# A change to a kernel

A Trainium2 kernel in raw Bass. Each change is traced through the code before it is run; then its result is given, and at the end why.

## The inputs

From the reference program:

~~~python
D_MODEL = 1024
BATCH = 1
SEQ = 256
DEPTH = 2
GRID_W = 64
CTX_LEN = 256
NORM_EPS = 1e-6
RW_HEAD_DIM = 64
RW_DIM = D_MODEL // 2
RW_HEADS = RW_DIM // RW_HEAD_DIM
RW_LORA_W = 32
RW_LORA_A = 32
RW_LORA_G = 96
RW_GN_EPS = 64e-5
RW_COLS = 3 * RW_DIM + 2 * RW_LORA_W + 2 * RW_LORA_A + RW_LORA_G
RW_SPLITS = (RW_DIM, 2 * RW_DIM, 3 * RW_DIM, 3 * RW_DIM + 2 * RW_LORA_W, 3 * RW_DIM + 2 * RW_LORA_W + 2 * RW_LORA_A)
MB_HEAD_DIM = 64
MB_DIM = D_MODEL // 2
MB_HEADS = MB_DIM // MB_HEAD_DIM
MB_GROUPS = 2
MB_STATE = 128
MB_CONV = 5
MB_CHUNK = 128
MB_XBC = MB_DIM + 2 * MB_GROUPS * MB_STATE
MB_COLS = MB_DIM + MB_XBC + 2 * MB_HEADS
MB_SPLITS = (MB_DIM, MB_DIM + MB_XBC)
MIX_IN = RW_COLS + MB_COLS
MIX_OUT = RW_DIM + MB_DIM
NA_HEAD_DIM = 64
NA_HEADS = D_MODEL // NA_HEAD_DIM
NA_KH = 8
NA_KW = 16
NA_QB = 16
NA_KB = 32
D_FF = 2816
N_EXPERTS = 8
TOP_K = 2
CONV_WIDTH = 3
D_CONV = 512
N_DIFF_HEADS = 4
DIFF_QK_DIM = 64
DIFF_V_DIM = 128
N_FOURIER_GROUPS = 8
def setup_inputs(seed=0):
    out = dict(first_inputs(seed))
    for name, value in second_inputs(seed + 1).items():
        if name != "x":
            out[name + "_2"] = value
    return out
def setup_inputs(seed=0):
    import zlib
    import numpy as np
    out = dict(_drawn_inputs(seed))
    spreads = {}
    factors = {'rw_w_up': 5.039,
     'rw_k_k': 2.896,
     'rw_k_a': 2.956,
     'rw_gn_w': 5.097,
     'rw_gn_b': 19.76,
     'mb_conv_b': 4.258,
     'mb_d': 4.603,
     'mb_norm_w': 2.811,
     'na_rpb': 27.257,
     'moe_router_b': 17.977,
     'ctx_2': 3.707,
     'ada_b_2': 5.807,
     'lambda_qk_2': 8.0,
     'subln_g_2': 8.0}
    for name, (base, spread) in spreads.items():
        noise = np.random.default_rng([zlib.crc32(name.encode()), seed]).standard_normal(out[name].shape)
        drawn = base * np.exp(spread * noise) if base else spread * noise
        out[name] = jnp.asarray(drawn.astype(out[name].dtype))
    for name, factor in factors.items():
        out[name] = (out[name] * factor).astype(out[name].dtype)
    return out
~~~

## The kernel

This version passes the check below. Parts that the changes do not touch are left out, as marked.

~~~python
import math
from contextlib import ExitStack
import numpy as np
import concourse.bass as bass
from concourse import mybir
F32 = mybir.dt.float32
ALU = mybir.AluOpType
ACT = mybir.ActivationFunctionType
AX = mybir.AxisListType
P = 128
D = 1024
KT = D // P
TC = 256
TL = 256
T = TC + TL
NCH = T // P
CTX, LAT = slice(0, TC), slice(TC, T)
# ... lines 18 to 50 left out
def pairs_of(g):
    return [n for n, group in enumerate(GROUP_OF) if group == g]
# ... lines 53 to 69 left out
CONSTS = [("ident", 128), ("mean", 128), ("head", 128), ("upper", 128), ("upper_in", 128),
# ... lines 71 to 73 left out
          ("first", 64), ("ones", 128), ("count", 128), ("heads", 128), ("one", 64)]
# ... lines 75 to 83 left out
def constants():
# ... lines 85 to 88 left out
    c["mean"] = np.full((P, P), 1.0 / D)
    c["ones"] = np.ones((P, P))
# ... lines 91 to 107 left out
    norm = 1 / math.sqrt(TL * P)
    c["dft_c"] = (norm * np.cos(ang)).reshape(2, P, TL).transpose(1, 0, 2).reshape(P, 512)
    c["dft_s"] = (-norm * np.sin(ang)).reshape(2, P, TL).transpose(1, 0, 2).reshape(P, 512)
    half = 16
# ... lines 112 to 173 left out
    def did(self, engine, *names):
        self.count[engine] = self.count.get(engine, 0) + 1
        for name in names:
            assert (engine, name) not in self.values, (engine, name)
            self.values[engine, name] = self.count[engine]
        return 1
    def at(self, engine, name):
        return 1 if self.known is None else self.known[engine, name]
# ... lines 182 to 188 left out
def build(nc, w, out, counts, stop="end"):
    did, at, now = counts.did, counts.at, counts.now
    PE, AC, VE, GP = "tensor", "scalar", "vector", "gpsimd"
    PEM, ACM, VEM = "tensor, experts", "scalar, experts", "vector, experts"
    slots, first = plan_slots(w)
    with ExitStack() as ctx:
        def sb(name, cols, *shape):
            t = ctx.enter_context(nc.sbuf_tensor(name, [P, cols], F32))
            return t[:, :]
        def sem(name):
            return ctx.enter_context(nc.semaphore(name))
# ... lines 200 to 211 left out
        hT, aT, mix = (cut(t, 0, KT, T) for t in (h_t, a_t, mix_t))
# ... lines 213 to 219 left out
        bank = [ctx.enter_context(nc.psum_tensor(f"bank{b}", [P, 512], F32))[:, :] for b in range(8)]
        def const(name, width=128):
            return consts[:, CO[name]:CO[name] + width]
# ... lines 223 to 234 left out
        pe_done, act_done, vec_done = sem("pe_done"), sem("act_done"), sem("vec_done")
# ... lines 236 to 241 left out
        block_info = ctx.enter_context(nc.sbuf_tensor("block_info", [1, 16], mybir.dt.int32))[:, :]
# ... lines 243 to 336 left out
        ac_ = cut(arena, 0, GROUPS_OF, 256)
        hid = cut(arena, 768, 2, GROUPS_OF, PART)
        gT = cut(arena, 2880, 2, GROUPS_OF, PART)
        yp, pgt = cut(arena, 5184, GROUPS_OF, 256), cut(arena, 5952, GROUPS_OF, 256)
        pm, pgw = cut(arena, 6720, 2, CAP), cut(arena, 6912, GROUPS_OF, 2, P)
        sgm = [cut(arena, 7680 + PART * i, PART) for i in range(2)]
        atok = cut(arena, 8384, 2, D)
        m_slots = [ring_t[:, MCOLS * i:MCOLS * i + MCOLS] for i in range(12)]
        m_slots += [arena[:, 13056 + MCOLS * i:13056 + MCOLS * i + MCOLS] for i in range(2)]
        UP_BANKS = ((0, 1, 2, 3, 4, 5), (6, 7, 0, 1, 2, 3))
        Y_BANKS = (6, 7, 5)
        lg, gates, ge, rank, chosen = (cut(small, 16 * i, 2, NE) for i in range(5))
        cmp_, cm2 = cut(small, 80, 2, NE, NE), cut(small, 208, 2, NE, NE)
        mx, sm = small[:, 336:338], small[:, 338:340]
        place = cut(small, 340, 2, NE)
        over, order = small[:, 356:372], small[:, 372:388]
        posb, gateb = cut(small, 388, 2, 14), cut(small, 416, 2, 14)
        which, w_pick, info = cut(small, 444, EXTRA, 16), cut(small, 524, EXTRA, 16), small[:, 604:620]
        place_past = cut(small, 620, 2, 2, NE)
        gb = cut(arena, 0, 4, TL)
        gc = cut(arena, 1024, 4, TL)
        vp = cut(arena, 2048, 4, TL + 2)
        q2, k2 = cut(arena, 3080, 4, TL), cut(arena, 4104, 4, T)
        v2 = cut(arena, 6152, NCH, 512)
        p2 = cut(arena, 8200, 2, 2, T)
        pt2 = cut(arena, 10248, 2, NCH, P)
        o2 = cut(arena, 11272, 8, P)
        DIFF_UNITS = [(hd, qt) for hd in range(4) for qt in range(2)]
        neg2, sum2, rec2 = (cut(small, 300 + 16 * i, 8, 2) for i in range(3))
        ratio2, ss2, scale2 = (small[:, 348 + 8 * i:356 + 8 * i] for i in range(3))
        rt = cut(arena, 12296, 2, TL)
        pd = cut(arena, 12808, 2, T)
        lamv = small[:, 0:8]
        lprod = cut(small, 16, 4, 64)
        G2 = cut(arena, 0, F2T, TL)
        fab = cut(arena, 0, 2, KT, 256)
        MODULATED = {0: (0, 0, 0), 1: (0, 0, 3), 2: (0, 1, 0), 3: (0, 1, 3), 5: (1, 0, 0),
                     7: (1, 0, 3), 9: (1, 1, 0), 11: (1, 1, 3), 13: (1, 0, 0)}
        GS = {0: 0, 1: 1, 2: 2, 3: 3, 5: 4, 7: 5, 9: 6, 11: 7, 13: 4}
        AFFINE = {6: 0, 8: 8, 10: 16, 12: 24}
        CENTRED = {st: hT if st == 13 else aT for st in (5, 6, 7, 8, 9, 10, 11, 12, 13)}
        SQUARES = {st: aT if st in (0, 1, 2, 4) else mix for st in range(14)}
        SUM_BANK = {st: {4: 4, 13: 3}.get(st, 0) for st in range(14)}
        partial = tmpB[:, TL:T]
        RAW = {7: 0, 11: 1}
        raw = a_t.rearrange("p (k t) -> p k t", k=KT)[:, :, 0:TL + 4]
        centred = hT[:, :, CTX]
        raw_row, wide_row = cut(arena, 8200, 5, TL), cut(arena, 14848, 2, TL)
        relu_row = cut(arena, 15360, 2, TL)
        weights_of = cut(arena, 13840, F2T, 4)
        moment = cut(arena, 14080, 2, KT, 32)
        token_row = cut(arena, 14592, TL)
        bias_c, bias_sq = arena[:, 14000:14008], arena[:, 14008:14016]
        bias_sum, bias_ms = arena[:, 14016:14017], arena[:, 14017:14018]
        tok = cut(arena, 14020, 10, 2)
        picks, token_sum = cut(arena, 14040, 3, 2), cut(arena, 14046, 2, 4)
        RAW_BANKS = (4, 5, 6, 7, 2, 3)
        R_, R2_, NRE_, A_, NAM_ = range(5)
        RESIDUALS = {6: "out2", 8: ("mlp", 0), 10: "fourier", 12: ("mlp", 1)}
        block = ctx.enter_context(nc.Block())
        @block.sync
        def _(sy):
            ada_src = w["w_ada"][0].rearrange("(k p) n -> p k n", p=P)
            sy.dma_start(cols, w["cols"]).then_inc(cols_in, 16)
            sy.dma_start(hT[:, :, CTX], w["ctxT"].rearrange("(k p) n -> p k n", p=P)).then_inc(h_in, 16)
            sy.dma_start(hT[:, :, LAT], w["xT"].rearrange("(k p) n -> p k n", p=P)).then_inc(h_in, 16)
            sy.dma_start(consts[:, 0:EARLY], w["consts"][:, 0:EARLY]).then_inc(consts_in, 16)
            for k in range(KT):
                sy.dma_start(ada_first[k], ada_src[:, k, 0:ADA_COLS]).then_inc(ada_in[k], 16)
            def ada_pair_in(u):
                if u:
                    sy.wait_ge(pe_done, at(PE, ("ada pair", u - 1)))
                else:
                    sy.wait_ge(vec_done, at(VE, ("norm", 0, KT - 1)))
                k, n0 = 2 * (u % 4), ADA_COLS * (1 + u // 4)
                sy.dma_start(ada_pair, ada_src[:, k:k + 2, n0:n0 + ADA_COLS]).then_inc(ada_more, 16)
            def load(s):
                old = s - RING
                if old < 0:
                    sy.wait_ge(pe_done, at(PE, ("ada", 3 if s < 2 else KT - 1)))
                else:
                    sy.wait_ge(pe_done, at(PE, ("slot", old)))
                sy.dma_start(slot(s), slots[s][2]).then_inc(w_full[s % RING], 16)
            def chunk_in(i):
                n, half = i // 2, i % 2
                b, layer = LATER[n // ADA]
                if i >= CHUNKS:
                    sy.wait_ge(vec_done, at(VE, ("chunk", i - CHUNKS)))
# ... lines 425 to 436 left out
            while s < len(slots):
# ... lines 438 to 458 left out
                if s == first["ffn"]:
                    sy.wait_ge(pe_done, at(PE, ("y", 15)))
                    for sl, name in ((CTX, "ctxT"), (LAT, "xT")):
                        sy.dma_start(hT[:, :, sl], w[name].rearrange("(k p) n -> p k n", p=P)
# ... lines 463 to 504 left out
                        expert = sy.value_load(block_info[0:1, bass.ds(e, 1)], min_val=0,
                                               max_val=NE - 1)
                        block_in(e, expert)
                    sy.wait_ge(pe_moe, blocks * per + per)
                load(s)
                if s == first["qkv"] + 11:
                    sy.wait_ge(vec_done, at(VE, ("norm", 2, KT - 1)))
                    sy.dma_start(hT[:, :, CTX], w["ctx2T"].rearrange("(k p) n -> p k n", p=P)
                                 ).then_inc(ctx2_in, 16)
                s += 1
            for k in range(0, KT, 2):
                sy.wait_ge(act_done, at(AC, ("norm", 12, k + 1, 1)))
                sy.dma_start(out.rearrange("(k p) n -> p k n", p=P)[:, k:k + 2, :], hT[:, k:k + 2, LAT]
                             ).then_inc(stored, 16)
            sy.wait_ge(stored, 4 * 16)
        @block.tensor
        def _(pe):
            mm = nc.tensor.matmul
            def full(s):
                pe.wait_ge(w_full[s % RING], filled(s))
                return slot(s)
            def add_tile(name, st, k, tile, b):
                i = mm(bank[b][:, 0:tile.shape[-1]], const("mean"), tile, start=(k == 0), stop=(k == KT - 1))
                if k == KT - 1:
                    i.then_inc(pe_done, did(PE, (name, st)))
            def square_in(st, sl, k):
                pe.wait_ge(act_done, at(AC, ("square", st, k)))
                add_tile("norm sum", st, k, SQUARES[st][:, k, sl], SUM_BANK[st])
            def two_in(name, st, acc, last, b):
                pe.wait_ge(pool_done, at(GP, (name, st)))
                n = acc.shape[-1]
                mm(bank[b][:, 0:n], const("mean"), acc, start=True, stop=False)
                if name == "norm sum":
                    pe.wait_ge(act_done, at(AC, ("square", st, KT - 1)))
                else:
                    pe.wait_ge(vec_done, at(VE, (RESIDUALS[st], KT - 1)))
                mm(bank[b][:, 0:n], const("mean"), last, start=False, stop=True
                   ).then_inc(pe_done, did(PE, (name, st)))
            def squares_two(st, sl):
                two_in("norm sum", st, SQUARES[st][:, 0, sl], SQUARES[st][:, KT - 1, sl], SUM_BANK[st])
            def residual_means(st):
                two_in("norm mean", st, partial, hT[:, KT - 1, LAT], 1)
# ... lines 547 to 552 stand in the diff
                    add_tile("norm mean", st, k, hT[:, k, LAT], 1)
            def keep_busy(n):
                for _ in range(n):
                    mm(bank[7][:, 0:256], ident, const("cs128", 256), start=True, stop=True,
                       skip_group_check=True)
            def normed(st, k):
                pe.wait_ge(act_done, at(AC, ("norm", st, k, 1)))
            def product(name, s0, n_slots, rhs, sl, banks, before, of=None, then=None):
                n = sl.stop - sl.start
                j = 0
                for s in range(s0, s0 + n_slots):
                    ws = full(s)
                    for t in range(2):
                        b = banks[j % len(banks)]
                        if j >= len(banks):
                            before(j - len(banks))
                        for k in range(KT):
                            if j == 0 and of is not None:
                                normed(of, k)
                            i = mm(bank[b][:, 0:n], ws[:, k, t * P:t * P + P], rhs[:, k, sl],
                                   start=(k == 0), stop=(k == KT - 1))
                        marks = [(name, j)] + ([("slot", s)] if t else [])
                        i.then_inc(pe_done, did(PE, *marks))
                        if then is not None and j:
                            then(j - 1)
                        j += 1
                if then is not None:
                    then(j - 1)
            def ada_tiles(k, ws, first_k, last_k):
                for t in range(4):
                    i = mm(bank[7][32 * t:32 * t + 2, :], csil[:, 0, k, :], ws[:, 512 * t:512 * t + 512],
                           start=first_k, stop=last_k, skip_group_check=True)
                return i
            def ada_turned(r):
                pe.wait_ge(act_done, at(AC, ("ada rows", r)))
                pick = ident[0:98, :].rearrange("p (t c) -> p t c", c=32)[:, :, 0:2]
                for q in range(4):
                    i = mm(bank[6][:, 8 * q:8 * q + 8], ada_rows[:, q * P:q * P + P], pick,
                           start=True, stop=True, skip_group_check=True)
                i.then_inc(pe_done, did(PE, ("ada turned", r)))
            def ada_pair_tiles(u):
# ... lines 594 to 601 left out
            squares_in(0, slice(0, T))
# ... lines 603 to 610 left out
            for c in range(NCH):
                for k in range(KT):
                    if c == 0:
                        normed(0, k)
# ... lines 615 to 826 left out
            def grown(name, u, p, by, i, halves=(0,)):
                t_ = half_of(TD, i, p, 0)
                for half in halves:
# ... lines 830 to 981 left out
            for j in range(FT):
                for i_, kind in enumerate(("ffn1", "ffn3")):
# ... lines 984 to 988 left out
                    for k in range(KT):
                        if j == 0 and i_ == 0:
                            normed(1, k)
# ... lines 992 to 1079 left out
            pe.wait_ge(pool_done, at(GP, ("norm mean", 13)))
            mm(bank[2][:, 0:TC], const("mean"), tmpB[:, CTX], start=True, stop=True
               ).then_inc(pe_done, did(PE, ("norm mean", 13)))
# ... lines 1083 to 1091 left out
            mm(bank[7][:, 0:8], const("ones"), const("count", 8), start=True, stop=True
# ... lines 1093 to 1095 left out
            for c in range(2):
                for k in range(KT):
                    if c == 0:
                        normed(3, k)
# ... lines 1100 to 1113 left out
            mm(bank[6][:, 8:16], const("ones"), chosen[:, 0, :], start=False, stop=True,
               skip_group_check=True)
            for c in range(2):
                i = mm(bank[6][:, 16:24], const("ones"), chosen[:, c, :], start=(c == 0),
# ... lines 1118 to 1173 left out
                        if k < KT - 1:
                            i.then_inc(pe_moe, mark(PEM, ("up", p, k)))
                for n, (p, c) in enumerate(DOWN):
                    ws = landed(32 + n)
                    for g in range(GROUPS_OF):
                        if n == 0 and g == 0:
                            of_vec(("gT", 0, 2))
                            of_vec(("hid", 1, 0))
                        if c == 0 and p == 1:
                            of_vec(("gT", 1, g))
                        for q in range(4):
                            i = mm(bank[Y_BANKS[g]][32 * q:32 * q + 32, 0:256],
                                   gT[:, p, g, 32 * c:32 * c + 32],
                                   ws[:, 256 * q:256 * q + 256], start=(n == 0),
                                   stop=(n == len(DOWN) - 1), skip_group_check=True)
                    i.then_inc(pe_moe, mark(PEM, ("down", n)))
                    if n == 7:
                        of_vec(("hid", 1, 2))
                        of_act_last(("y", 2))
                        outputs_back().then_inc(pe_moe, mark(PEM, "back"))
                    if n == 14:
                        of_vec(("h", KT - 1))
                        of_vec("Pg")
                        for g in range(GROUPS_OF):
                            for c in range(2):
                                i = nc.tensor.transpose(bank[1 + g // 2][:, 256 * (g % 2) + c * P:
                                                                         256 * (g % 2) + c * P + P],
                                                        pgw[:, g, c, :], ident)
                        i.then_inc(pe_moe, mark(PEM, "gates turned"))
                    if n == 16:
                        of_vec("P")
                        gather().then_inc(pe_moe, mark(PEM, "gather"))
            def marked(engine, *names):
                return 1
            for e in range(NE - 1):
                expert_block(e, marked)
            pe.wait_ge(vec_done, at(VE, "blocks"))
            blocks = pe.value_load(block_info[0:1, 13:14], min_val=NE, max_val=NE + EXTRA)
            with pe.Fori(NE - 1, blocks) as e:
                expert_block(e, did)
            counts.values[PEM, ("per", "moe")] = counts.count[PEM] - per
# ... lines 1215 to 1221 stand in the diff
                for k in range(KT):
                    i = mm(bank[6 + j // 2][:, o:o + 256], ws[:, k, j % 2 * P:j % 2 * P + P], aT[:, k, CTX],
# ... lines 1224 to 1245 stand in the diff
                    pe.wait_ge(vec_done, at(VE, ("rope", n - 2)))
                pe.wait_ge(act_done, at(AC, ("k2", n) if n < 4 else ("in2", n + 4)))
                mm(bank[6 + n % 2][:, 0:TL], const("turn"), src, start=True, stop=True
                   ).then_inc(pe_done, did(PE, ("turn", n)))
            for j in range(4):
                s = first["kv2"] + j // 2
                ws = full(s)
                if j >= 2:
                    pe.wait_ge(act_done, at(AC, ("k2", j - 2)))
                for k in range(KT):
                    if j == 0:
                        normed(5, k)
                    i = mm(bank[2 + j % 2][:, 0:TL], ws[:, k, j % 2 * P:j % 2 * P + P], aT[:, k, LAT],
                           start=(k == 0), stop=(k == KT - 1))
                i.then_inc(pe_done, did(PE, ("k2", j), *([("slot", s)] if j % 2 else [])))
            for n in range(4):
                half, c = n // 2, 2 + n % 2
                s = first["kv2"] + 2 + half
                ws = full(s)
                pe.wait_ge(act_done, at(AC, ("v2 ctx", n) if n < 2 else ("v2", n - 2)))
                for k in range(KT):
                    i = mm(bank[5 - n % 2][:, 0:256], aT[:, k, c * P:c * P + P], ws[:, k, :],
                           start=(k == 0), stop=(k == KT - 1))
                i.then_inc(pe_done, did(PE, ("v2", n), *([("slot", s)] if c == 3 else [])))
                turn(n)
            pe.wait_ge(act_done, at(AC, ("k2", 3)))
            product("in2", first["in2"], 8, aT, LAT, [2, 3],
                    lambda j: pe.wait_ge(act_done, at(AC, ("in2", j))),
                    then=lambda j: turn(j - 4) if 8 <= j < 12 else None)
            pe.wait_ge(act_done, at(AC, ("in2", 15)))
            pe.wait_ge(vec_done, at(VE, ("rope", 7)))
            def scores2(w_):
                hd, qt = DIFF_UNITS[w_]
                for cp in range(2):
                    hp = slice(64 * cp, 64 * cp + 64)
                    if w_ >= 2:
                        pe.wait_ge(act_done, at(AC, ("exp2", w_ - 2, cp)))
                    i = mm(bank[2 * (w_ % 2) + cp], q2[hp, hd, qt * P:qt * P + P], k2[hp, hd, :],
                           start=True, stop=True)
                i.then_inc(pe_done, did(PE, ("s2", w_)))
            def weights_turned2(w_):
# ... lines 1287 to 1290 left out
            def values2(w_):
# ... lines 1292 to 1296 left out
                for m in range(NCH):
                    i = mm(bank[6 + w_ % 2][:, o:o + P], pt2[:, w_ % 2, m, :], v2[:, m, hd * P:hd * P + P],
# ... lines 1299 to 1315 left out
            def outwards(name, s0, st, rhs):
                mm(bank[1][:, 0:KT], const("mean"), col("ln_b_2", AFFINE[st], KT), start=True, stop=True
                   ).then_inc(pe_done, did(PE, ("bias mean", st)))
                def bias_square(j):
                    if j == 1:
                        pe.wait_ge(vec_done, at(VE, ("bias sq", st)))
                        mm(bank[1][:, KT:2 * KT], const("mean"), bias_sq, start=True, stop=True
# ... lines 1323 to 1337 left out
            def token_sums(post):
                for part, of in enumerate((lambda k: centred[:, k, :], lambda k: mix[:, k, LAT])):
                    for k in range(KT):
                        if part:
                            pe.wait_ge(act_done, at(AC, ("square", post, k)))
# ... lines 1343 to 1364 left out
            def mlp(i, st):
# ... lines 1366 to 1390 left out
                squares_in(st + 1, LAT)
# ... lines 1392 to 1394 left out
            mean_after(9, 8)
            squares_in(9, LAT)
            keep_busy(7)
            n = 0
            for c in range(2):
                for g in range(0, KT, 2):
                    if n >= 2:
                        pe.wait_ge(act_done, at(AC, ("fab", n - 2)))
                    for m in range(2):
                        if c == 0:
                            normed(9, g + m)
                        i = mm(bank[2 + n % 2][:, 256 * m:256 * m + 256],
                               aT[:, g + m, TC + c * P:TC + c * P + P], const("cs128", 256),
                               start=True, stop=True, skip_group_check=True)
                    i.then_inc(pe_done, did(PE, ("fab", n)))
                    n += 1
            pe.wait_ge(act_done, at(AC, ("fab", 7)))
            dft = (cut(const("dft_c", 512), 0, 2, TL), cut(const("dft_s", 512), 0, 2, TL))
            for g in range(KT):
                if g >= 2:
                    pe.wait_ge(act_done, at(AC, ("fm", g - 2)))
                for c in range(2):
                    for part in range(2):
                        i = mm(bank[4 + g % 2][:, 0:TL], fab[:, c, g, part * P:part * P + P],
                               dft[part][:, c, :], start=(c + part == 0), stop=(c + part == 2))
                i.then_inc(pe_done, did(PE, ("fm", g)))
            pe.wait_ge(act_done, at(AC, ("fm", KT - 1)))
            outwards("fourier", first["fourier"], 10, mix)
            mlp(1, 11)
        @block.scalar
        def _(ac):
            act = nc.scalar.activation
            def square(st, sl, k):
                src = CENTRED[st] if st in CENTRED else hT
                act(SQUARES[st][:, k, sl], src[:, k, sl], ACT.Square
                    ).then_inc(act_done, did(AC, ("square", st, k)))
            def squares_after(st, sl, name):
                for k in range(KT):
                    ac.wait_ge(vec_done, at(VE, (name, k)))
                    square(st, sl, k)
            def root(st, sl):
                n = sl.stop - sl.start
                ac.wait_ge(vec_done, at(VE, ("var", st)))
                act(tmpB[:, 0:n], tmpA[:, 0:n], ACT.Sqrt).then_inc(act_done, did(AC, ("sqrt", st)))
            def centred_squares(st, sl):
# ... lines 1440 to 1445 stand in the diff
                    ac.wait_ge(pe_done, at(PE, ("ada", KT - 1)))
                    ada_rows_out(0)
                    ac.wait_ge(vec_done, at(VE, ("gs", 0)))
                apply(st, sl)
            def apply(st, sl):
                for k in range(KT):
                    ac.wait_ge(vec_done, at(VE, ("norm", st, k)))
                    for s in range(2):
                        if SEQS[s].start < sl.start or SEQS[s].stop > sl.stop:
                            continue
                        dst, bias = aT, 0.0
                        if st in MODULATED:
                            scale, bias = gs[:, GS[st], k, s:s + 1], mod(*MODULATED[st], k, s)
                        elif st in AFFINE:
                            dst = hT
                            scale = col("ln_g_2", AFFINE[st] + k)
                            bias = col("ln_b_2", AFFINE[st] + k)
                        else:
                            dst, scale = hT, col("norm_final", k)
                        src = hT if st == 13 else aT
                        act(dst[:, k, SEQS[s]], src[:, k, SEQS[s]], ACT.Identity, bias=bias,
                            scale=scale).then_inc(act_done, did(AC, ("norm", st, k, s)))
            def copy(name, dst, src, scale=1.0):
                act(dst, src, ACT.Copy, scale=scale).then_inc(act_done, did(AC, name))
            def ada_rows_out(r):
                copy(("ada rows", r), ada_rows, bank[7][0:98, :])
            ac.wait_ge(cols_in, 16)
            for i, name in enumerate(("c_ctx", "c", "c_ctx_2", "c_2")):
                act(csil[:, i // 2, :, i % 2], col(name, 0, 8), ACT.Silu
                    ).then_inc(act_done, did(AC, ("cond", i)))
            ac.wait_ge(h_in, 2 * 16)
            for k in range(KT):
                square(0, slice(0, T), k)
            norm(0, slice(0, T))
            ac.wait_ge(pe_done, at(PE, ("zg", 0)))
            for c in range(NCH):
                act(zg[:, c, 0:256], bank[2 + c][:, 0:256], ACT.Silu).then_inc(act_done, did(AC, ("zg", 0, c)))
            for c in range(NCH):
                ac.wait_ge(pe_done, at(PE, ("zg dt", c)))
                ac.wait_ge(vec_done, at(VE, "dt_raw" if c == NCH - 1 else ("dt_raw", c)))
                act(zg[:, c, 256:512], bank[DT_BANKS[c]][:, 0:256], ACT.Silu
                    ).then_inc(act_done, did(AC, ("zg", 1, c)))
            ac.wait_ge(vec_done, at(VE, "xpad edges"))
            def xbc_copy(j):
                ac.wait_ge(pe_done, at(PE, ("xbc", j)))
                copy(("xbc", j), xpad[:, j, :, 2:TC + 2],
# ... lines 1492 to 1567 left out
            for c in range(NCH):
                ac.wait_ge(pe_done, at(PE, ("vt", c)))
                copy(("vt", c), vt[:, c, :], bank[LATE_BANKS[1][c]])
            for j in range(4):
                ac.wait_ge(pe_done, at(PE, ("gate", j)))
                copy(("gate", j), gate[:, j, :], bank[LATE_BANKS[0][j]])
# ... lines 1574 to 1582 left out
            def out_of(name, u, b, dst):
                ac.wait_ge(pe_done, at(PE, (name, u)))
                copy((name, u), dst, cut(bank[b], 0, 4, P))
            def power_out(name, u, i):
                for p in range(2):
                    ac.wait_ge(pe_done, at(PE, (name, u, p)))
                    copy((name, u, p), ED[i][:, p, 0:256], bank[POWER_BANK[p]][:, 0:256])
            def bridge_out(u, lv):
                for p in range(2):
                    ac.wait_ge(pe_done, at(PE, ("Z", u, lv, p)))
                    copy(("Z", u, lv, p), zt[:, 2 * p:2 * p + 2, :], cut(bank[POWER_BANK[p]], 0, 2, P))
# ... lines 1594 to 1596 left out
            for u in range(len(UNITS)):
# ... lines 1598 to 1606 left out
                copy(("xs", u), xs, cut(bank[0], 0, 2, P))
# ... lines 1608 to 1610 left out
                copy(("us", u), us, cut(bank[0], 0, 2, P))
# ... lines 1612 to 1619 left out
            def first_parts(ns):
                for n in ns:
# ... lines 1622 to 1624 left out
                    for s in range(2):
                        copy(("first part", n, s), sums[n % SUMS][:, s, :], chunk[2 * n % CHUNKS][:, 0, :],
                             csil[:, LATER[n // ADA][0], 0, s:s + 1])
            for k in range(KT):
                ac.wait_ge(vec_done, at(VE, ("mix res", k)))
                square(1, slice(0, T), k)
# ... lines 1631 to 1634 left out
            def later_rows_out(g):
                if g in LAYER_AT:
# ... lines 1637 to 1640 left out
                    copy(("later rows", of), later_rows, bank[ROWS_BANK])
# ... lines 1642 to 1648 left out
            for k in range(KT):
                later_rows_out(FT + k)
                ac.wait_ge(vec_done, at(VE, ("ffn res", k)))
                square(2, slice(0, T), k)
# ... lines 1653 to 1656 left out
            for j in range(KT):
                ac.wait_ge(pe_done, at(PE, ("q1", j)))
                copy(("q1", j), q1[:, j, :], bank[1 + j % 2][:, 0:TL], HD ** -0.5)
            for j in range(KT):
                ac.wait_ge(pe_done, at(PE, ("k1", j)))
                copy(("k1", j), k1[:, j, :], bank[1 + j % 2])
            for n in range(16):
                ac.wait_ge(pe_done, at(PE, ("v1", n)))
                copy(("v1", n), v1[:, n % 4, 256 * (n // 4):256 * (n // 4) + 256],
# ... lines 1666 to 1672 left out
            for u in range(len(NA_UNITS)):
                if u + 1 < len(NA_UNITS):
                    weights(u + 1)
                for q in range(2):
                    ac.wait_ge(pe_done, at(PE, ("pt1", u, q)))
                    copy(("pt1", u, q), pt[u % 2][q], cut(bank[4 + q], 0, NCH, P))
            for k in range(KT):
                ac.wait_ge(vec_done, at(VE, ("centre", 13, k)))
                square(13, CTX, k)
            for k in range(KT):
                if k == 5:
                    root(13, CTX)
                ac.wait_ge(vec_done, at(VE, ("na res", k)))
                square(3, LAT, k)
            norm(3, LAT)
            ac.wait_ge(vec_done, at(VE, "lg max"))
            act(small[:, 32:48], small[:, 32:48], ACT.Exp).then_inc(act_done, did(AC, "ge"))
            for n in range(4):
                ac.wait_ge(pe_done, at(PE, ("atok", n)))
                copy(("atok", n), atok[:, n // 2, 512 * (n % 2):512 * (n % 2) + 512], bank[2 + n])
            apply(13, CTX)
            per = at(ACM, ("per", "moe"))
            pper, vper = at(PEM, ("per", "moe")), at(VEM, ("per", "moe"))
            ac.wait_ge(act_done, now(AC))
            counts.count[ACM] = per
            act(small[:, 700:701], ident[:, 0:1], ACT.Copy).then_inc(ac_moe, per)
            ac.wait_ge(vec_done, at(VE, "blocks"))
            blocks = ac.value_load(block_info[0:1, 13:14], min_val=NE, max_val=NE + EXTRA)
            with ac.Fori(0, blocks) as e:
                def of_pe(name):
                    ac.wait_ge(pe_moe, e * pper + at(PEM, name))
                for p in range(2):
                    for g in range(GROUPS_OF):
                        n = GROUPS_OF * p + g
                        of_pe(("gu", p, g))
                        if n >= 2:
                            ac.wait_ge(ve_moe, e * vper + at(VEM, ("hid", (n - 2) // 3, (n - 2) % 3)))
                        act(sgm[n % 2], bank[UP_BANKS[p][2 * g]][:, 0:PART], ACT.Silu
                            ).then_inc(ac_moe, did(ACM, ("sg", p, g)))
                of_pe("gates turned")
                act(pgt[:, 0:2, :], cut(bank[1], 0, 2, 256), ACT.Copy).then_inc(ac_moe, did(ACM, "gates 0"))
                act(pgt[:, 2, :], bank[2][:, 0:256], ACT.Copy).then_inc(ac_moe, did(ACM, "gates"))
                of_pe(("down", len(DOWN) - 1))
                for g in range(GROUPS_OF):
# ... lines 1717 to 1724 stand in the diff
                copy(("k2 ctx", h), k2[:, 2 * h:2 * h + 2, CTX], cut(bank[6 + h], 0, 2, 256))
            for c in range(2):
                ac.wait_ge(pe_done, at(PE, ("v2 ctx", c)))
                copy(("v2 ctx", c), v2[:, c, :], bank[5 - c])
            for j in range(4):
                ac.wait_ge(pe_done, at(PE, ("k2", j)))
                copy(("k2", j), k2[:, j, LAT], bank[2 + j % 2][:, 0:TL])
            for n in range(4):
                ac.wait_ge(pe_done, at(PE, ("v2", n)))
                copy(("v2", n), v2[:, 2 + n % 2, 256 * (n // 2):256 * (n // 2) + 256],
                     bank[5 - n % 2][:, 0:256])
            ac.wait_ge(vec_done, at(VE, "vp edge 1"))
            for j in range(16):
                ac.wait_ge(pe_done, at(PE, ("in2", j)))
                src = bank[2 + j % 2][:, 0:TL]
                if j < 4:
                    copy(("in2", j), gc[:, j, :], src)
                elif j < 8:
                    copy(("in2", j), vp[:, j - 4, 1:TL + 1], src)
                elif j < 12:
                    copy(("in2", j), q2[:, j - 8, :], src, HD ** -0.5)
                else:
                    copy(("in2", j), gb[:, j - 12, :], src)
            ac.wait_ge(vec_done, at(VE, "lam sums"))
            act(lamv[:, 2:4], lamv[:, 0:2], ACT.Exp).then_inc(act_done, did(AC, "lam"))
            def weights2(w_):
                for cp in range(2):
                    ac.wait_ge(vec_done, at(VE, ("m2", w_, cp)))
                    act(p2[:, w_ % 2, cp, :], bank[2 * (w_ % 2) + cp], ACT.Exp, bias=neg2[:, w_, cp:cp + 1],
                        accum_out=sum2[:, w_, cp:cp + 1]).then_inc(act_done, did(AC, ("exp2", w_, cp)))
            def square2(w_):
                ac.wait_ge(pe_done, at(PE, ("o2", w_)))
                act(rt[:, w_ % 2, 0:P], bank[6 + w_ % 2][:, P * (w_ // 2):P * (w_ // 2) + P], ACT.Square,
                    accum_out=ss2[:, w_:w_ + 1]).then_inc(act_done, did(AC, ("o2 sq", w_)))
            weights2(0)
            for w_ in range(len(DIFF_UNITS)):
                if w_ + 1 < len(DIFF_UNITS):
                    weights2(w_ + 1)
                ac.wait_ge(pe_done, at(PE, ("pt2", w_)))
                copy(("pt2", w_), pt2[:, w_ % 2, :, :], cut(bank[4 + w_ % 2], 0, NCH, P))
                if w_ >= 1:
# ... lines 1766 to 1770 left out
            copy("o_attn 0", mix[:, 4:8, TC:TC + P], cut(bank[0], 0, 4, P), col("subln_g_2", 0))
            def mlp(i, st):
                post = st - 1
                for k in range(KT):
                    ac.wait_ge(vec_done, at(VE, ("centre", post, k)))
                    act(mix[:, k, LAT], centred[:, k, :], ACT.Square
                        ).then_inc(act_done, did(AC, ("square", post, k)))
                ac.wait_ge(pe_done, at(PE, ("token sums", post)))
                copy(("token row", post), token_row, bank[0][:, 0:TL])
# ... lines 1780 to 1784 left out
                copy(("row", R2_, post), raw_row[:, R2_, :], bank[0][:, TL:T])
                copy(("row", R_, post), raw_row[:, R_, :], bank[0][:, 0:TL])
                copy(("row", NRE_, post), raw_row[:, NRE_, :], bank[1][:, TL:T])
                def hidden(j):
                    ac.wait_ge(vec_done, at(VE, ("raw sum", i, j)))
# ... lines 1790 to 1794 left out
                for j in range(F2T):
                    ac.wait_ge(pe_done, at(PE, (("mlp1", i), j)))
                    copy(("raw weights", i, j), weights_of[:, j, :], bank[RAW_BANKS[j % len(RAW_BANKS)]][:, TL:TL + 4])
                    if j:
                        hidden(j - 1)
                    if 10 <= j < 10 + KT:
                        k = j - 10
                        ac.wait_ge(pool_done, at(GP, ("residual", post, k)))
                        act(hT[:, k, LAT], hT[:, k, LAT], ACT.Identity, bias=col("ln_b_2", AFFINE[post] + k),
# ... lines 1804 to 1810 left out
            for n in range(8):
                ac.wait_ge(pe_done, at(PE, ("fab", n)))
                copy(("fab", n), fab[:, n // 4, 2 * (n % 4):2 * (n % 4) + 2, :],
                     bank[2 + n % 2].rearrange("p (a b) -> p a b", a=2))
            for g in range(KT):
                ac.wait_ge(pe_done, at(PE, ("fm", g)))
                copy(("fm", g), mix[:, g, LAT], bank[4 + g % 2][:, 0:TL])
# ... lines 1818 to 1821 left out
        def _(gp):
# ... lines 1823 to 1837 left out
            def sum_of(name, st, dst, tile, arrived, n=KT - 1):
                for k in range(1, n):
                    if k == 1:
                        arrived(0)
                    else:
                        gp.wait_ge(pool_done, at(GP, (name, st, k - 1)))
                    arrived(k)
                    G.tensor_tensor(dst, dst if k > 1 else tile(0), tile(k), ALU.add
                                    ).then_inc(pool_done, did(GP, (name, st) if k == n - 1 else (name, st, k)))
            def sum_of_squares(st, sl):
                sum_of("norm sum", st, SQUARES[st][:, 0, sl], lambda k: SQUARES[st][:, k, sl],
                       lambda k: gp.wait_ge(act_done, at(AC, ("square", st, k))))
            def sum_of_residuals(st):
                sum_of("norm mean", st, partial, lambda k: hT[:, k, LAT],
# ... lines 1852 to 1854 left out
            sum_of("norm mean", 13, tmpB[:, CTX], lambda k: hT[:, k, CTX], lambda k: gp.wait_ge(ctx2_in, 16), KT)
            sum_of_squares(13, CTX)
            sum_of_squares(3, LAT)
            def residual_normed(post):
                gp.wait_ge(act_done, at(AC, ("row", R_, post)))
                for k in range(KT):
                    G.tensor_tensor(hT[:, k, LAT], centred[:, k, :], raw_row[:, R_, :], ALU.mult
# ... lines 1862 to 1867 left out
        def _(ve):
# ... lines 1869 to 1871 left out
            def centre(st, sl):
                n = sl.stop - sl.start
                ve.wait_ge(pe_done, at(PE, ("norm mean", st)))
                for k in range(KT):
                    V.tensor_tensor(CENTRED[st][:, k, sl], hT[:, k, sl], bank[2 if st == 13 else 1][:, 0:n],
                                    ALU.subtract).then_inc(vec_done, did(VE, ("centre", st, k)))
            def variance(st, sl):
                n = sl.stop - sl.start
                ve.wait_ge(pe_done, at(PE, ("norm sum", st)))
                V.tensor_scalar(tmpA[:, 0:n], bank[SUM_BANK[st]][:, 0:n],
                                LN_EPS if st in CENTRED else RMS_EPS, None, ALU.add
                                ).then_inc(vec_done, did(VE, ("var", st)))
            def scaled(st, sl):
# ... lines 1885 to 1888 left out
                src = CENTRED[st] if st in CENTRED else hT
                dst = hT if st == 13 else aT
# ... lines 1891 to 1901 left out
            def residual(name, j, src, gate, seqs):
                for s in seqs:
                    part = src[:, SEQS[s]] if len(seqs) == 2 else src
                    V.scalar_tensor_tensor(hT[:, j, SEQS[s]], part, mod(*gate, j, s), hT[:, j, SEQS[s]],
                                           ALU.mult, ALU.add
                                           ).then_inc(vec_done, did(VE, (name, j) if s else (name, j, "ctx")))
# ... lines 1908 to 1968 left out
            op("mu sum", V.tensor_tensor(mu0, col("mu_prev", 0, 13), col("mu_next", 0, 13), ALU.add))
            op("mu0", V.tensor_scalar(mu0, mu0, -1.0, 1.0, ALU.mult, ALU.add))
            op("1 - k_a", V.tensor_scalar(less_ka, col("rw_k_a", 0, 4), -1.0, 1.0, ALU.mult, ALU.add))
            op("mug sum", V.tensor_tensor(mu0g[0:96, :], mug[0:96, 0:1], mug[0:96, 1:2], ALU.add))
# ... lines 1973 to 2080 left out
                        op(("st", u), V.tensor_tensor(cut(st_m, 0, 8, HD), cut(st_m, 0, 8, HD),
                                                      wide(etot[:, :, None], 8, HD), ALU.mult))
# ... lines 2083 to 2235 left out
            for u, (d, c, pg) in enumerate(UNITS):
# ... lines 2237 to 2277 left out
                op(("s sum", u), V.tensor_tensor(stt_, sin_[u % 2], cut(bank[6], 0, 2, P), ALU.add))
# ... lines 2279 to 2296 left out
            op("yr sum", V.tensor_reduce(m_, yh, AX.X, ALU.add))
            op("yr mean", V.tensor_scalar(m_, m_, 1.0 / HD, None, ALU.mult))
# ... lines 2299 to 2395 left out
            op("gate sum", V.tensor_reduce(sm, gates, AX.X, ALU.add))
            op("gate 1/sum", V.reciprocal(mx, sm))
# ... lines 2398 to 2451 left out
            op("over sum", V.tensor_reduce(info[:, 13:14], over, AX.X, ALU.add))
# ... lines 2453 to 2455 left out
            def back_added(f, inc, counter, name):
                V.scalar_tensor_tensor(hT[:, f, LAT], bank[f // 2][:, 256 * (f % 2):256 * (f % 2) + 256],
                                       mod(0, 1, 5, f, 1), hT[:, f, LAT], ALU.mult, ALU.add
# ... lines 2459 to 2567 left out
            def add_scaled(name, j, src, gate):
                op((name, j, "gated"), V.tensor_scalar(tmpA[:, 0:TL], src, mod(*gate, j, 1), None, ALU.mult))
                op((name, j), V.scalar_tensor_tensor(hT[:, j, LAT], hT[:, j, LAT], ALPHA, tmpA[:, 0:TL],
                                                     ALU.mult, ALU.add))
            def raw_constants(post):
# ... lines 2573 to 2577 left out
                ve.wait_ge(pe_done, at(PE, ("bias mean", post)))
                op(("bias sum", post), V.tensor_reduce(bias_sum, bank[1][:, 0:KT], AX.X, ALU.add))
# ... lines 2580 to 2591 left out
            def outwards(name, post, gate):
                raw_constants(post)
                for j in range(KT):
                    ve.wait_ge(pe_done, at(PE, (name, j)))
                    add_scaled(name, j, bank[2 + j % 2][:, 0:TL], gate)
                    V.tensor_scalar(raw[:, j, 0:TL], hT[:, j, LAT], raw[:, j, TL:TL + 1], None, ALU.mult
# ... lines 2598 to 2601 left out
            def token_moments(post):
# ... lines 2603 to 2607 left out
                op(("token sum", post), V.tensor_reduce(
# ... lines 2609 to 2623 left out
            def mlp(i, st):
                post = st - 1
                ve.wait_ge(pe_done, at(PE, ("norm mean", post)))
                for k in range(KT):
                    V.tensor_tensor(centred[:, k, :], hT[:, k, LAT], bank[1][:, 0:TL], ALU.subtract
# ... lines 2629 to 2635 left out
                for j in range(F2T):
# ... lines 2637 to 2642 left out
                    for q, part in ((NAM_, 0), (R2_, 1), (NRE_, 2)):
                        op(("raw sum", i, j) if part == 2 else ("raw part", i, j, part),
# ... lines 2645 to 2672 left out
def bias_by_query(rpb):
    cols_ = np.clip(np.arange(GRID_W)[None, :] - np.arange(GRID_W)[:, None] + NA_KW - 1,
                    0, 2 * NA_KW - 2)
    halves = [rpb[:, 5 - half:11 - half][:, :, cols_].transpose(2, 0, 1, 3) for half in range(2)]
    return np.ascontiguousarray(np.concatenate(halves, axis=0).reshape(P, -1))
# ... lines 2678 to 2689 left out
def kernel(**inputs):
# ... lines 2691 to 2695 left out
    arrays["ctxT"] = np.ascontiguousarray(inputs["ctx"][0].T)
# ... lines 2697 to 2706 left out
~~~

## The check

Each version is built for the chip and then run in the instruction-level simulator with its race detector on. The run must end, and the outputs must be finite and agree with the reference within bounds. A version can fail by a data race, a semaphore race, a deadlock, NaN or inf, wrong values, a read of memory that it has not written, or a refusal by the build. The simulator fills memory that was never written with NaN and refuses most reads of bytes that still belong to an earlier tile.

## Change 1, to the kernel above

~~~diff
--- before.py
+++ after.py
@@ -547,6 +547,16 @@
             def squares_in(st, sl):
                 for k in range(KT):
                     square_in(st, sl, k)
+            def grouped(name, st, tile, arrived):
+                for k in range(KT):
+                    arrived(k)
+                    i = mm(bank[0][32 * (k % 4):32 * (k % 4) + 32, 0:TL], const("ones", 32), tile(k),
+                           start=(k < 4), stop=(k >= 4), skip_group_check=True)
+                i.then_inc(pe_done, did(PE, ("group", name, st)))
+            def groups_added(name, st, b):
+                pe.wait_ge(act_done, at(AC, ("group", name, st)))
+                mm(bank[b][:, 0:TL], const("mean"), partial, start=True, stop=True
+                   ).then_inc(pe_done, did(PE, (name, st)))
             def mean_after(st, before_st):
                 for k in range(KT):
                     pe.wait_ge(act_done, at(AC, ("norm", before_st, k, 1)))
@@ -1215,7 +1225,10 @@
             pe.wait_ge(ac_moe, blocks * aper + aper)
             pe.wait_ge(ve_moe, blocks * vper + vper)
             outputs_back().then_inc(pe_done, did(PE, "back last"))
-            squares_in(4, LAT)
+            def squares_grouped(st):
+                grouped("norm sum", st, lambda k: SQUARES[st][:, k, LAT],
+                        lambda k: pe.wait_ge(act_done, at(AC, ("square", st, k))))
+            squares_grouped(4)
             def context_keys(j):
                 ws = full(first["kv2"] + j // 2)
                 o = 256 * (j % 2)
@@ -1224,22 +1237,27 @@
                            start=(k == 0), stop=(k == KT - 1), skip_group_check=True)
                 if j % 2:
                     i.then_inc(pe_done, did(PE, ("k2 ctx", j // 2)))
-            def context_values(c):
-                for half in range(2):
+            def context_values(c, halves=(0, 1)):
+                for half in halves:
                     ws = full(first["kv2"] + 2 + half)
                     for k in range(KT):
                         i = mm(bank[5 - c][:, 256 * half:256 * half + 256], aT[:, k, c * P:c * P + P],
                                ws[:, k, :], start=(k == 0), stop=(k == KT - 1), skip_group_check=True)
-                i.then_inc(pe_done, did(PE, ("v2 ctx", c)))
+                if half:
+                    i.then_inc(pe_done, did(PE, ("v2 ctx", c)))
             pe.wait_ge(act_done, at(AC, ("norm", 13, KT - 1, 0)))
             context_keys(0)
+            groups_added("norm sum", 4, SUM_BANK[4])
             context_keys(1)
-            mean_after(5, 4)
             context_keys(2)
-            squares_in(5, LAT)
+            grouped("norm mean", 5, lambda k: hT[:, k, LAT], lambda k: normed(4, k))
             context_keys(3)
+            groups_added("norm mean", 5, 1)
             context_values(0)
-            context_values(1)
+            squares_grouped(5)
+            context_values(1, (0,))
+            groups_added("norm sum", 5, SUM_BANK[5])
+            context_values(1, (1,))
             def turn(n):
                 src = k2[:, n, LAT] if n < 4 else q2[:, n - 4, :]
                 if n >= 2:
@@ -1440,6 +1458,9 @@
                 for k in range(KT):
                     ac.wait_ge(vec_done, at(VE, ("centre", st, k)))
                     square(st, sl, k)
+            def group_out(name, st):
+                ac.wait_ge(pe_done, at(PE, ("group", name, st)))
+                copy(("group", name, st), partial, bank[0][:, 0:TL], 1.0 / 32)
             def norm(st, sl):
                 root(st, sl)
                 if st == 0:
@@ -1717,8 +1738,11 @@
                     act(yp[:, g, :], bank[Y_BANKS[g]][:, 0:256], ACT.Copy).then_inc(ac_moe, did(ACM, ("y", g)))
             counts.values[ACM, ("per", "moe")] = counts.count[ACM] - per
             squares_after(4, LAT, "moe res")
+            group_out("norm sum", 4)
             norm(4, LAT)
+            group_out("norm mean", 5)
             centred_squares(5, LAT)
+            group_out("norm sum", 5)
             norm(5, LAT)
             for h in range(2):
                 ac.wait_ge(pe_done, at(PE, ("k2 ctx", h)))
~~~

### Trace

1. Hunks in order.
 - PE helpers: `grouped` makes eight matmuls into `bank[0][32*(k%4)…, 0:TL]` with `const("ones", 32)`. `groups_added` makes one mean matmul over `partial`. New `pe_done` and `act_done` marks `("group", name, st)`.
 - PE after the experts: `squares_in(4, LAT)` becomes `squares_grouped(4)`, so the first target moves from `SUM_BANK[4]` = bank 4 to bank 0.
 - PE context part: `context_values` gets `halves`; the mean of stage 5 and the squares of stage 5 become grouped, with bank 0, bank 1 and bank 0 as targets.
 - ACT helper: `group_out` copies `bank[0][:, 0:TL]` to `partial` with scale 1/32.
 - ACT sequence: three `group_out` calls around `norm(4)`, `centred_squares(5)` and `norm(5)`.

2. Arithmetic. For k=0, the all-ones [128, 32] stationary puts the column sum S0 on partitions 0 to 31; k=4 adds S4 there. k=3 and k=7 fill partitions 96 to 127. After the copy each partition holds (Sq + Sq+4)/32. `const("mean")` is 1/1024 over 128 partitions, 32 per group, so the result is (S0+…+S7)/1024. This equals the old mean over D = 1024. The values are right.

3. Do the four `start=True` writes clear each other's sums? k=0..3 start in four different quadrants. The Trainium skill's page on PSUM says `first_mm` clears the bank only over the quadrants written. k=4 has `start=False` and finds the bits of quadrant 0 set by k=0. All 128 partitions of columns 0:256 are written before `group_out` reads them. Output partitions 0, 32, 64 and 96 with 32 columns are legal column tiles, and the moving operand has 256 columns. Accumulation closes on `start=(k < 4), stop=(k >= 4)`.

4. Operands. `ones` is listed with 128 columns, so a 32-wide slice is inside it, and PE already reads `const("ones")` in the router part. `partial = tmpB[:, TL:T]` is written by ACT before PE reads it: `groups_added` waits `at(AC, ("group", name, st))`. `root` writes only `tmpB[:, 0:256]` for these stages, which is disjoint from columns 256:512.

5. Can the second copy overwrite `partial` while the first mean matmul reads it? `group_out("norm mean", 5)` waits for the group mark of stage 5's mean. PE issues that group after `groups_added("norm sum", 4, …)`, and the skill's TensorE page says matmuls complete in program order. The third copy waits for the group of squares 5, issued after `groups_added("norm mean", 5, 1)`. Both reuses are ordered.

6. Wait cycle? ACT: squares 4, group copy 4, norm 4, group copy mean 5, squares 5, group copy sum 5, norm 5, then the `k2 ctx` copies. PE: group 4, keys 0, sum 4, keys 1 and 2, group mean 5 (needs norm 4, which needs sum 4, already issued), keys 3, mean 5, values 0, group squares 5, half of values 1, sum 5, the other half. No PE step waits for an ACT step that needs a later PE step. The `norm 13` wait is met before the ACT expert loop. No deadlock shows.

7. `context_values`. c=0 runs halves 0 and 1 and marks `("v2 ctx", 0)` once. c=1 runs half 0 with no mark, then half 1 with the mark. `did` would assert on a repeated name and none repeats. Bank 4 is written by half 0 of c=1 after `squares_grouped(5)`, whose waits come through norm 4, hence after the `var 4` read of bank 4. Half 1's start comes after half 0's sums are complete. This closes.

8. Bank 0 at its first reuse. `outputs_back()` on PE produces the last expert outputs; `back_added` on VectorE reads them as `bank[f // 2][:, 256 * (f % 2):…]`. So f=0 reads bank 0 columns 0:256, f=1 reads bank 0 columns 256:512, f=2 and 3 read bank 1, and f=6 and 7 read bank 3. ACT then has `squares_after(4, LAT, "moe res")`: it waits `at(VE, (name, k))` and squares tile k. The final VectorE loop itself is left out; the printed per-tile names and the reader give this layout, read here in ascending order.

9. Question: when PE writes bank 0 with k=0, is the f=1 read finished? `squares_grouped(4)` at k=0 has one wait, `at(AC, ("square", 4, 0))`. That square waited for `("moe res", 0)`, so the f=0 read is finished. The read for `("moe res", 1)` is the next VectorE instruction and nothing makes PE wait for it before the k=0 matmul. Only k=1's wait, `("square", 4, 1)`, covers it, and the k=0 write to `bank[0][0:32, 0:TL]` has already been issued by then.

10. Do the bytes meet? No: columns 0:256 against 256:512. The bank and quadrant do: both touch bank 0 on partitions 0 to 31. The skill's PSUM page says TensorE writing and VectorE reading one bank × quadrant at once is `PSUM_COLLISION`, disjoint columns included, and asks for guards by bank. In the old code the same step wrote `SUM_BANK[4]`, set by `{4: 4, 13: 3}`, a bank outside 0 to 3. The change ignores that exception for the group sums and uses it only in `groups_added`.

11. Would timing hide it? The f=1 read of 256 fp32 from PSUM is about (120+256)/0.96 = 392 ns after f=0. The ACT square of 256 columns is at least 186+213 = 399 ns, and only then does the matmul start. The windows are close and may miss each other in time, but no semaphore orders them. A checker that asks for an order by bank reports it; one that looks only at bytes or at actual overlap may not.

12. Later bank 0 uses. Group mean 5 waits `("norm", 4, 0, 1)`, which follows the group copy 4 on ACT through `var 4`. Group squares 5 waits `("square", 5, 0)`, which follows `centre 5`, `norm mean 5` and its group copy. `groups_added("norm sum", 5, 0)` waits for the copy out of bank 0. These close. Bank 1 for mean 5 comes after all of norm 4, so after all `moe res` reads.

13. Weighing. Arithmetic, flags, `partial` and the wait graph hold. The one open item is the k=0 group matmul into bank 0 while the `moe res` 1 read of the same bank is unordered. It is met at the first new instruction after the experts. The expected result is a PSUM bank conflict reported as a race; the remaining doubt is whether disjoint columns with near-miss timing are reported.

Verdict before the run: it fails with a data race (chance of passing: 30 in 100).

### Result

The version failed with a data race.

~~~text
PsumBankConflict: PSUM bank conflict (core 0): PE WRITE(bank0) and the earlier DVE READ(bank0) both use PSUM bank 0, partitions 0-31, and nothing orders them: the earlier instruction is DVE instruction #2572 and engine PE is only synchronized with DVE instructions through #2571.
Prior Instruction I-22166 : DVE TensorScalarPtr out=[dt.float32@h_set+768:[[4096, 128], [1, 256]]] in=[dt.float32@bank0_set+256:[[512, 128], [1, 256]], dt.float32@mods_set+179:[[384, 128], [1, 1]], dt.float32@h_set+768:[[4096, 128], [1, 256]]] op0=AluOpType.mult reverse0=False op1=AluOpType.add reverse1=False apply_transpose=False is_tensor_scalar_addr=False is_scalar_tensor_tensor=True is_tensor_tensor_scan=False negate_second_output=False  update:S[vec_done]++1
Current Instruction I-12460 :  PE Matmult wait:S[act_done]>=799 out=[dt.float32@bank0_set:[[512, 32], [1, 256]]] in=[dt.float32@a_set+256:[[4096, 128], [1, 256]], dt.float32@consts_set+4036:[[4484, 128], [1, 32]]] start_tensor_calc=True stop_tensor_calc=False tile_size=(128, 32) tile_position=(0, 0) 
~~~

## Trying a fix

Steps 9 and 10 found this fault. PE's k=0 matmul, held only by act_done>=799, writes bank0 partitions 0-31. DVE #2572, the ("moe res", 1) read at bank0_set+256, is unordered because PE is synchronized only through #2571. A wait for that mark must precede the group; later tiles and groups are covered.

~~~diff
--- before.py
+++ after.py
@@ -1229,4 +1229,5 @@
                 grouped("norm sum", st, lambda k: SQUARES[st][:, k, LAT],
                         lambda k: pe.wait_ge(act_done, at(AC, ("square", st, k))))
+            pe.wait_ge(vec_done, at(VE, ("moe res", 1)))
             squares_grouped(4)
             def context_keys(j):
~~~

The added wait puts both VectorE reads of bank 0 before the k=0 write. Its mark needs only the outputs of "back last", which PE has already issued, so no cycle arises, and no count changes. Later group writes follow the ACT copies out of bank 0. Remaining risk lies in left-out VectorE lines that may use tmpB or these banks, and in a second fault hidden behind the first; neither is visible in the printed code. Chance of passing: 85 in 100.

The patched version passed the check.

The run confirms that the direct wait on `("moe res", 1)` removes the conflict, and that all three groups pass in bank 0; the patched version was not run on a chip. The patch cures the fault, giving up only the overlap of the k=0 matmul with that VectorE read. The forecast's "Its mark needs only the outputs" was a guess about the left-out VectorE loop.

## Why change 1 failed

Between two engines, PSUM is ordered by bank and quadrant, not by bytes; the Trainium skill's PSUM page states the rule and the check applies it. Before the change, `squares_in(4, LAT)` wrote `SUM_BANK[4]`, a bank that no `back_added` read touches.

The skill says disjoint columns of one bank and quadrant still collide, with an error and wrong data, so a chip would be harmed if the two overlap in time (not run).

The trace in hindsight. The forecast before the run was right. Steps 9 and 10 decided it and hold: the first gives the exact pair, the second the rule and the contrast with `SUM_BANK[4]`.

Step 8 rested on a left-out VectorE loop, "read here in ascending order"; the message's second tile, read just after the last instruction that PE was synchronized with, bears that order out. Step 11's doubt is settled: the checker reports missing order by bank even for disjoint columns. Step 12's closure of the later bank 0 uses is borne out by the patched version, which keeps all three groups in bank 0 and passes.

To carry over. When a matmul target moves to another PSUM bank, list every earlier read and write by another engine of that whole bank on the same quadrants, and check that each is ordered before the first write there, by that write's own wait or by an earlier one on its engine. In this code a wait that rises with k, on a mark that itself waited only for read k, as `("square", 4, k)` did for `("moe res", k)`, covers only the reads up to k.
